# A change to a kernel

A Trainium2 kernel in Tile. Each change is traced through the code before it is run; then its result is given, and at the end why.

## The inputs

From the reference program:

~~~python
D_MODEL = 1024
BATCH = 1
SEQ = 512
DEPTH = 1
RET_HEADS = 4
RET_QK_DIM = 128
RET_V_DIM = 256
RET_CHUNK = 128
RET_QK_WIDTH = RET_HEADS * RET_QK_DIM
RET_V_WIDTH = RET_HEADS * RET_V_DIM
ROPE_BASE = 10000.0
SGU_GROUPS = 4
SGU_GROUP_DIM = 256
SGU_CHUNK = 128
SGU_WIDTH = SGU_GROUPS * SGU_GROUP_DIM
IN_WIDTHS = (RET_QK_WIDTH, RET_QK_WIDTH, RET_V_WIDTH, RET_V_WIDTH, SGU_WIDTH, SGU_WIDTH, D_MODEL, D_MODEL)
IN_WIDTH = 7168
IN_SPLITS = (512, 1024, 2048, 3072, 4096, 5120, 6144)
PEER_HEADS = 8
PEER_N_KEYS = 128
PEER_N_EXPERTS = PEER_N_KEYS * PEER_N_KEYS
PEER_KEY_DIM = 256
PEER_HALF = PEER_KEY_DIM // 2
PEER_TOPK = 16
PEER_TOKEN_BLOCK = 128
N_MOD = 6
EPS = 1e-6
_first_inputs = first_inputs
_narrow_inputs = first_inputs
DEPTH_2 = 2
CTX_LEN = 256
GRID_W = 64
BLOCK = 128
WINDOW = 128
NEG_INF = -1e30
H_A = 8
HKV_A = 2
G_A = H_A // HKV_A
HD_A = 64
SCALE_A = HD_A ** -0.5
H_B = 8
Q_LORA = 384
KV_LORA = 256
NOPE_B = 64
ROPE_B = 32
V_B = 64
W_C = 512
def setup_inputs(seed=0):
    out = dict(first_inputs(seed))
    for name, value in second_inputs(seed + 1).items():
        if name != "x":
            out[name + "_2"] = value
    return out
def setup_inputs(seed=0):
    import zlib
    import numpy as np
    out = dict(_drawn_inputs(seed))
    spreads = {}
    factors = {'c_2': 2.751,
     'ctx_2': 42.282,
     'c_ctx_2': 41.87,
     'b_mod_2': 8.0,
     'g_pre_2': 8.0,
     'g_post_2': 8.0,
     'sink_2': 8.0,
     'g_qa_2': 64.0,
     'w_qb_2': 37.139,
     'g_kva_2': 64.0,
     'w_kvb_2': 36.604,
     'conv_w_2': 2.753}
    for name, (base, spread) in spreads.items():
        noise = np.random.default_rng([zlib.crc32(name.encode()), seed]).standard_normal(out[name].shape)
        drawn = base * np.exp(spread * noise) if base else spread * noise
        out[name] = jnp.asarray(drawn.astype(out[name].dtype))
    for name, factor in factors.items():
        out[name] = (out[name] * factor).astype(out[name].dtype)
    return out
~~~

## The kernel

This version passes the check below. Parts that the changes do not touch are left out, as marked.

~~~python
from contextlib import ExitStack
import numpy as np
import concourse.bass as bass
import concourse.tile as tile
from concourse import mybir
F32 = mybir.dt.float32
F32R = mybir.dt.float32r
I32 = mybir.dt.int32
U32 = mybir.dt.uint32
AF = mybir.ActivationFunctionType
OP = mybir.AluOpType
AX = mybir.AxisListType
PSUM = bass.MemoryType.PSUM
T = 512
TC = 256
TX = T + TC
D = 1024
EPS = 1e-6
SA = 64 ** -0.5
SB = 96 ** -0.5
class Kern:
    def __init__(self, tc, a, out, dbg):
        self.tc, self.nc, self.a, self.out, self.dbg = tc, tc.nc, a, out, dbg
        self.es = ExitStack()
    def pool(self, name, bufs=1, space=None, scope=None):
        kw = {} if space is None else {"space": space}
        return (scope or self.es).enter_context(self.tc.tile_pool(name=name, bufs=bufs, **kw))
    def load(self, dst, src):
        self.nc.sync.dma_start(dst, src)
    def store(self, dst, src):
        self.nc.scalar.dma_start(dst, src)
    def mm3(self, ps, lh, ll, rh, rl, first, last):
        mm = self.nc.tensor.matmul
        mm(ps, lh, rh, start=first, stop=False)
        mm(ps, lh, rl, start=False, stop=False)
        mm(ps, ll, rh, start=False, stop=last)
    def chain(self, ps, pairs):
        n = len(pairs)
        for i, (lh, ll, rh, rl) in enumerate(pairs):
            self.mm3(ps, lh, ll, rh, rl, i == 0, i == n - 1)
    def fm(self, ps, w, c0, m, x, lo=0, hi=T):
        kc = w[0].shape[1]
        self.chain(ps, [(w[0][:, k, c0:c0 + m], w[1][:, k, c0:c0 + m], x[0][:, k, lo:hi], x[1][:, k, lo:hi])
                        for k in range(kc)])
    def tm(self, ps, w, c0, n, x, t0):
        kc = w[0].shape[1]
        self.chain(ps, [(x[0][:, k, t0:t0 + 128], x[1][:, k, t0:t0 + 128], w[0][:, k, c0:c0 + n], w[1][:, k, c0:c0 + n])
                        for k in range(kc)])
    def split(self, hi, lo, x, psum=False, pool=True):
        nc = self.nc
        nc.scalar.copy(hi, x)
# ... lines 52 to 62 stand in the diff
        nc, pool = self.nc, self.small
        i = pool.tile([128, n], I32, name=tag + "i", tag=tag + "i")
        y = pool.tile([128, n], F32, name=tag + "y", tag=tag + "y")
        t = pool.tile([128, n], F32, name=tag + "t", tag=tag + "t")
        nc.vector.tensor_scalar(out=i, in0=v.bitcast(I32), scalar1=1, scalar2=None, op0=OP.logical_shift_right)
        nc.vector.tensor_scalar(out=y.bitcast(I32), in0=i, scalar1=-1.0, scalar2=float(0x5F3759DF), op0=OP.mult, op1=OP.add)
        for _ in range(3):
            nc.vector.tensor_tensor(t, y, y, op=OP.mult)
            nc.vector.scalar_tensor_tensor(t, t, 0.5, v, op0=OP.mult, op1=OP.mult)
            nc.vector.scalar_tensor_tensor(y, t, 1.5, y, op0=OP.subtract, op1=OP.mult, reverse0=True)
        return y
    def col_stats(self, ps, srcs, nt):
        n = len(srcs)
        for k in range(n):
            for i in range(nt):
                self.nc.tensor.matmul(ps[:, i:i + 1], srcs[k][:, i * 128:(i + 1) * 128], self.ones,
                                      start=(k == 0 and i == 0), stop=(k == n - 1 and i == nt - 1))
    def bcast(self, ps, cols, nt):
        for i in range(nt):
            self.nc.tensor.matmul(ps[:, i * 128:(i + 1) * 128], cols[:, i:i + 1].to_broadcast([128, 128]), self.ident,
                                  start=True, stop=True)
    def rstd_of(self, ps, nt, dim):
        v = self.small.tile([128, nt], F32, name="var", tag="var%d" % nt)
        self.nc.vector.tensor_scalar(out=v, in0=ps[:, :nt], scalar1=1.0 / dim, scalar2=EPS, op0=OP.mult, op1=OP.add)
        return self.rsqrt(v, nt, "rs%d" % nt)
    def rstd_rows(self, x, kc, nt, sp, ps_fn, tags=("sqa", "sq")):
        nc, w = self.nc, nt * 128
        acc = sp.tile([128, w], F32, name="sqa", tag=tags[0], bufs=1)
        for k in range(kc):
# ... lines 92 to 99 left out
        y = self.rstd_of(sps, nt, kc * 128)
# ... lines 101 to 103 left out
    def norm_mod(self, x, kc, nt, h, gvec, shift, sp, ps_fn):
        nc, w = self.nc, nt * 128
        bps = self.rstd_rows([x[:, k, :] for k in range(kc)], kc, nt, sp, ps_fn)
        for k in range(kc):
# ... lines 108 to 119 left out
    def build(self):
# ... lines 121 to 128 left out
        self.ones = self.const.tile([128, 1], F32, name="ones")
        nc.vector.memset(self.ones, 1.0)
        self.mod = self.const.tile([128, 48], F32, name="mod")
        self.mods = [[self.const.tile([128, 24], F32, name="md%d%d" % (l, w)) for w in range(2)] for l in range(2)]
        self.gv = self.const.tile([128, 16], F32, name="gv")
        self.small = self.pool("small", 2)
        self.hp = self.pool("h")
        dr = self.pool("dr", space=bass.MemoryType.DRAM)
        self.hd = [dr.tile([128, 8, T], F32, name="hd%d" % g) for g in range(16)]
        self.gd = [dr.tile([128, 128, 32], F32, name="gd%d" % b) for b in range(16)]
        self.xd = [dr.tile([128, 8, T], F32, name="xd%d" % l) for l in range(2)]
        self.cd = [dr.tile([128, 6, 256], F32, name="cd%d" % l) for l in range(2)]
        self.h = self.hpair()
        with ExitStack() as s:
            xp = self.pool("x", scope=s)
            self.x = xp.tile([128, 8, T], F32, name="x")
            self.first_mixer()
            self.experts()
            self.first_out()
        self.second()
        self.es.close()
    def first_mixer(self):
        nc, a, x, h = self.nc, self.a, self.x, self.h
        v_, split = self.v_, self.split
        with ExitStack() as s1:
# ... lines 154 to 160 stand in the diff
            def mps():
                return pm.tile([128, 512], F32, name="mm", tag="mm")
            def stp():
                return pst.tile([128, 512], F32, name="st", tag="st")
            def gate_u(w, c, pool, tag):
                ps = mps()
                self.fm(ps, w, c * 128, 128, h)
                u = pool.tile([128, T], F32, name="u", tag=tag)
                nc.scalar.activation(out=u, in_=ps, func=AF.Tanh, scale=0.5)
                return u, ps
            def ada(sp, j0, j1, cb):
                scr = sp.tile([128, D], F32, name="scr", tag="scr", bufs=1)
                for j in range(j0, j1):
                    wa = wp.tile([128, 2, D], F32, name="wa", tag="wr", bufs=3)
                    self.load(wa, a["wada"][j].rearrange("p (i k) -> p i k", i=2))
                    for i in range(2):
                        self.matvec(wa[:, i, :], cb, scr, self.mod[:, 2 * j + i:2 * j + i + 1])
                sl = slice(2 * j0, 2 * j1)
                nc.vector.tensor_tensor(self.mod[:, sl], self.mod[:, sl], v_("b_ada")[:, sl], op=OP.add)
            def act_row(sp):
                cb = sp.tile([128, D], F32, name="cb")
                self.load(cb, a["c"].to_broadcast([128, D]))
                nc.scalar.activation(out=cb, in_=cb, func=AF.Silu)
                return cb
            with ExitStack() as s0:
                p0 = self.pool("p0", scope=s0)
# ... lines 187 to 193 left out
            with ExitStack() as s2:
                zp = self.pool("zp", scope=s2)
                z = (zp.tile([128, 8, T], F32R, name="zh"), zp.tile([128, 8, T], F32R, name="zl"))
                with ExitStack() as s3:
                    rp = self.pool("rp", scope=s3)
                    yps = self.pool("yps", 1, PSUM, s3)
# ... lines 200 to 203 left out
                    for hd in range(4):
# ... lines 205 to 208 left out
                        for c in range(2):
# ... lines 210 to 217 left out
                            qh = rp.tile([128, T], F32R, name="qh", tag="qh%d" % c, bufs=1)
                            ql = rp.tile([128, T], F32R, name="ql", tag="ql%d" % c, bufs=1)
                            split(qh, ql, t1)
                            qk.append((qh, ql))
                        (qh, ql), (kh, kl) = qk
# ... lines 223 to 231 left out
                        for j in range(4):
# ... lines 233 to 235 left out
                            self.mm3(ps[:, :wd], kh[:, js], kl[:, js], qh[:, j * 128:], ql[:, j * 128:], True, True)
# ... lines 237 to 241 left out
                            for c in range(2):
                                cs = slice(c * 128, (c + 1) * 128)
                                self.mm3(yp[c][:, j * 128:], vh[:, j, cs], vl[:, j, cs], smh[:, :wd], sml[:, :wd], j == 0, j == 3)
# ... lines 245 to 277 left out
                with ExitStack() as s3:
                    rp = self.pool("rq", 2, scope=s3)
                    pa = self.pool("pa", scope=s3)
# ... lines 281 to 290 left out
            with ExitStack() as s2:
                yp_ = self.pool("yg", scope=s2)
                y = (yp_.tile([128, 8, T], F32R, name="yh"), yp_.tile([128, 8, T], F32R, name="yl"))
                with ExitStack() as s3:
                    vp = self.pool("vn", scope=s3)
# ... lines 296 to 302 left out
                    lng = vp.tile([128, D], F32, name="lng")
                    self.load(lng, a["sgu_ln_g"].to_broadcast([128, D]))
                    lnb = vp.tile([128, D], F32, name="lnb")
                    self.load(lnb, a["sgu_ln_b"].to_broadcast([128, D]))
                    sv = [vp.tile([128, D], F32, name="sv%d" % n) for n in range(4)]
                    gp = self.pool("gu", 3, scope=s3)
# ... lines 309 to 344 left out
                with ExitStack() as s3:
                    rp = self.pool("rr", 2, scope=s3)
# ... lines 347 to 354 left out
                            nc.gpsimd.tensor_tensor(ma[:, 2 * j + c, :], ma[:, 2 * j + c, :], us[c], op=OP.add)
            mp = self.pool("mh", scope=s1)
            m = (mp.tile([128, 8, T], F32R, name="mh"), mp.tile([128, 8, T], F32R, name="ml"))
            for k in range(8):
                nc.scalar.activation(out=m[0][:, k, :], in_=ma[:, k, :], func=AF.Copy, scale=0.5)
                nc.vector.scalar_tensor_tensor(m[1][:, k, :], ma[:, k, :], 0.5, m[0][:, k, :].bitcast(F32),
                                               op0=OP.mult, op1=OP.subtract)
            xs = mp.tile([128, 8, T], F32, name="xs")
            self.load(xs, a["xT"])
            for j in range(4):
                w = next_w()
                for c in range(2):
                    ps = mps()
                    self.fm(ps, w, c * 128, 128, m)
                    k = 2 * j + c
                    nc.vector.scalar_tensor_tensor(x[:, k, :], ps, self.mod[:, 16 + k:17 + k], xs[:, k, :], op0=OP.mult, op1=OP.add)
            if "x1" in self.dbg:
                self.load(self.dbg["x1"], x)
    def experts(self):
        nc, a, x, h = self.nc, self.a, self.x, self.h
        with ExitStack() as s1:
            p0 = self.pool("p0b", scope=s1)
            pst = self.pool("pstb", 2, PSUM, s1)
            g = self.gv[:, 8:16]
            nc.vector.scalar_tensor_tensor(g, self.mod[:, 32:40], 1.0, self.v_("norm2_g"), op0=OP.add, op1=OP.mult)
# ... lines 380 to 389 stand in the diff
                    for i in range(2):
                        w = self.wget(ws, a["eu"][g * 8 + q * 2 + i].rearrange("p (k n) -> p k n", k=8), 8, 128)
                        ps = pu.tile([128, T], F32, name="u", tag="u")
                        self.fm(ps, w, 0, 128, h)
                        nc.scalar.activation(out=hb[:, i, :], in_=ps, func=AF.Gelu)
                    self.store(self.hd[g][:, 2 * q:2 * q + 2, :], hb)
        with ExitStack() as s1:
            vp = self.pool("vp", 2, scope=s1)
            pa = self.pool("pacc", 1, PSUM, s1)
            row = vp.tile([128, D], F32, name="row", tag="row", bufs=1)
            self.load(row, a["c2"].to_broadcast([128, D]))
            nc.scalar.activation(out=row, in_=row, func=AF.Silu)
            scr = vp.tile([128, D], F32, name="scr", tag="scr", bufs=1)
            todo = [(l, j) for l in range(2) for j in range(24)]
            acc = [pa.tile([128, T], F32, name="acc%d" % c) for c in range(8)]
            for g in range(16):
                gt = vp.tile([128, 16, 8, 32], F32, name="gt", tag="gt", bufs=2)
                for b in range(16):
                    self.load(gt[:, b], self.gd[b][:, g * 8:(g + 1) * 8, :])
                ht = vp.tile([128, 8, T], F32, name="ht", tag="ht", bufs=2)
                self.load(ht, self.hd[g])
                for q in range(8):
                    raw = vp.tile([128, D], F32, name="vr", tag="vr", bufs=4)
                    self.load(raw, a["ev"][g * 8 + q])
                    vh = vp.tile([128, D], F32R, name="vh", tag="vh")
                    vl = vp.tile([128, D], F32R, name="vl", tag="vl")
                    self.split(vh, vl, raw)
                    at = vp.tile([128, T], F32, name="at", tag="at")
# ... lines 418 to 422 left out
                    for c in range(8):
                        cs = slice(c * 128, (c + 1) * 128)
                        self.mm3(acc[c], vh[:, cs], vl[:, cs], ah, al, g == 0 and q == 0, g == 15 and q == 7)
                for l, j in todo[3 * g:3 * g + 3]:
                    wm = vp.tile([128, D], F32, name="wm", tag="wm", bufs=2)
                    self.load(wm, a["wmod"][l, j])
                    self.matvec(wm, row, scr, self.mods[l][0][:, j:j + 1])
# ... lines 430 to 446 left out
    def route(self, ws, pu):
        nc, a, h = self.nc, self.a, self.h
        with ExitStack() as s1:
            ip = self.pool("ip", scope=s1)
            pr = self.pool("pr", 1, PSUM, s1)
# ... lines 452 to 458 left out
            with ExitStack() as s2:
                rp = self.pool("r1", scope=s2)
                sk = rp.tile([128, 16, 128], F32, name="sk")
                self.load(sk, a["subT"])
                for q in range(16):
                    w = self.wget(ws, a["wq"][q].rearrange("p (k n) -> p k n", k=8), 8, 128)
                    ps = pu.tile([128, T], F32, name="uq", tag="u")
# ... lines 466 to 468 left out
                    sps = pr.tile([128, 4, 128], F32, name="sps", tag="sps", bufs=2)
# ... lines 470 to 476 left out
            with ExitStack() as s2:
                rp = self.pool("r2", scope=s2)
                idf = rp.tile([128, 4, 8, 2, 16], F32, name="idf")
                nc.vector.tensor_copy(idf, idx)
                for n in range(4):
# ... lines 482 to 496 left out
                    for w_ in range(2):
# ... lines 498 to 508 left out
                        kt = rp.tile([128, 8, 16], F32, name="kt", tag="kt", bufs=2)
                        nc.vector.tensor_reduce(out=kt, in_=oh, axis=AX.X, op=OP.add)
                        src.append(kt)
                    src.append(e)
                    tps = pr.tile([128, 3, 128], F32, name="tps", tag="tps", bufs=1)
# ... lines 514 to 516 left out
            with ExitStack() as s2:
                rp = self.pool("r3", 2, scope=s2)
# ... lines 519 to 522 left out
                for b in range(16):
                    stg = rp.tile([128, 128, 32], F32, name="stg", tag="stg")
                    for c in range(4):
# ... lines 526 to 531 left out
                        for q in range(2):
                            gps = pr.tile([128, 4, 128], F32, name="gps", tag="gps", bufs=2)
# ... lines 534 to 538 left out
    def first_out(self):
        nc, x = self.nc, self.x
        with ExitStack() as s:
            p0 = self.pool("n0", scope=s)
            pp = self.pool("n0p", 2, PSUM, s)
# ... lines 544 to 558 left out
    def win(self, ws, l, n):
        off = WOFF[l][n]
        k, w = WSHAPE[n]
        return self.wget(ws, self.a["w2"][off:off + 128 * k * w].rearrange("(p k n) -> p k n", p=128, k=k), k, w)
    def silu2(self, ws, l, name, sp, tag, bufs, mm, h, tq):
        nc = self.nc
        w = self.win(ws, l, name)
        ps = mm()
        self.fm(ps[:, :tq], w, 0, 128, h, 0, tq)
        u = sp.tile([128, tq], F32, name="sz", tag=tag, bufs=bufs)
        nc.scalar.activation(out=u, in_=ps[:, :tq], func=AF.Tanh, scale=0.5)
        nc.vector.scalar_tensor_tensor(u, u, 1.0, ps[:, :tq], op0=OP.add, op1=OP.mult)
        return u
# ... lines 572 to 592 left out
    def lat(self, ws, l, names, g, sp, mm, st, h, tq, dst, tags=("lr", "sqa", "sq")):
        nc, n = self.nc, len(names)
        raw = sp.tile([128, n, tq], F32, name="lr", tag=tags[0], bufs=1)
        for i, nm in enumerate(names):
# ... lines 597 to 599 left out
            nc.scalar.copy(raw[:, i, :], ps[:, :tq])
        bps = self.rstd_rows([raw[:, i, :] for i in range(n)], n, tq // 128, sp, st, tags[1:])
        for i in range(n):
            nc.vector.scalar_tensor_tensor(raw[:, i, :], raw[:, i, :], g[:, i:i + 1], bps, op0=OP.mult, op1=OP.mult)
            if dst is not None:
                self.split(dst[0][:, i, :], dst[1][:, i, :], raw[:, i, :])
        return raw
    def conv(self, ws, l, sp, mm, h, tq, yy):
        nc = self.nc
        for j in range(4):
# ... lines 610 to 615 left out
            cs = sp.tile([128, tq], F32, name="cs", tag="cs", bufs=2)
            nc.scalar.copy(cs, proj("cc"))
# ... lines 618 to 620 left out
            nc.vector.tensor_tensor(z[:, 1:tq + 1], cs, proj("uc"), op=OP.mult)
            nc.vector.tensor_scalar(out=cs, in0=z[:, 0:tq], scalar1=cw[:, 0:1], scalar2=None, op0=OP.mult)
            nc.vector.scalar_tensor_tensor(cs, z[:, 1:tq + 1], cw[:, 1:2], cs, op0=OP.mult, op1=OP.add)
            nc.vector.scalar_tensor_tensor(cs, z[:, 2:tq + 2], cw[:, 2:3], cs, op0=OP.mult, op1=OP.add)
            nc.vector.tensor_tensor(cs, cs, proj("bc"), op=OP.mult)
            sz = self.silu2(ws, l, "zc%d" % j, sp, "sz", 2, mm, h, tq)
            nc.gpsimd.tensor_tensor(cs, cs, sz, op=OP.mult)
            self.split(yy[:, 0, j, :], yy[:, 1, j, :], cs)
# ... lines 629 to 637 left out
            nc.vector.tensor_scalar(out=nb, in0=mx, scalar1=-scale, scalar2=sink, op0=OP.mult, op1=OP.min)
        p = sp.tile([128, w], F32, name="p", tag="p", bufs=2)
        sm = sm_.tile([128, 1], F32, name="sm", tag="sm", bufs=4)
        nc.scalar.activation(out=p, in_=ps[:, lo:hi], func=AF.Exp, bias=nb, scale=scale, accum_out=sm)
        if sink is not None:
            e = sm_.tile([128, 1], F32, name="es", tag="es", bufs=4)
            nc.scalar.activation(out=e, in_=sink, func=AF.Exp, bias=nb, scale=-1.0)
            nc.vector.tensor_tensor(sm, sm, e, op=OP.add)
        nc.vector.reciprocal(sm, sm)
        nc.vector.tensor_scalar(out=p, in0=p, scalar1=sm, scalar2=None, op0=OP.mult)
        n = w // 128
        i = 0
        while i < n:
            j = i + 1
            while j < n and j < i + 3 and slots[j] == slots[j - 1] + 1:
                j += 1
            t = tp()
            for b in range(i, j):
                nc.tensor.transpose(t[:, (b - i) * 128:(b - i + 1) * 128], p[:, b * 128:(b + 1) * 128], self.ident)
            tv = t[:, :(j - i) * 128].rearrange("p (b q) -> p b q", q=128)
            s = slice(slots[i], slots[i] + j - i)
            self.split(pt[0][:, s, t0:t0 + 128], pt[1][:, s, t0:t0 + 128], tv, psum=True)
            i = j
    def latent_attention(self, ws, l, sp, lp, mm, sc, tp, pv, h, tq, kv, nk, kr, yy):
        nc = self.nc
        nq, nb = tq // 128, nk // 128
        spans = [(0, T), (T, TX)] if nk == TX else [(0, nk)]
        ql = (sp.tile([128, 3, tq], F32R, name="qlh"), sp.tile([128, 3, tq], F32R, name="qll"))
        kts = [[sp.tile([96, nk], F32R, name="kt%d%d" % (i, j)) for j in range(2)] for i in range(2)]
        self.lat(ws, l, ["qlb0", "qlb1", "qlb2"], self.v_("g_qa_2")[:, 3 * l:3 * l + 3], lp, mm, sc, h, tq, ql,
                 ("pt0", "qh", "p"))
        for i in range(2):
            self.split(kts[i][0][64:96], kts[i][1][64:96], kr[64:96], pool=False)
        q2 = v = None
        for pr in range(4):
            if pr % 2 == 0:
                wv = self.win(ws, l, "vb%d" % (pr // 2))
                v = [sp.tile([128, nb, 256], F32R, name="v", tag="v%d" % i, bufs=1) for i in range(2)]
                for n in range(nb):
                    ps = mm()
                    self.tm(ps[:, :256], wv, 0, 256, kv, n * 128)
                    self.split(v[0][:, n, :], v[1][:, n, :], ps[:, :256], psum=True)
                if tq == T:
                    w = self.win(ws, l, "sw%d" % (pr // 2))
                    ps = mm()
                    self.fm(ps, w, 0, 128, ql)
                    q2 = sp.tile([128, T], F32, name="q2", tag="q2", bufs=1)
                    nc.vector.tensor_tensor(q2, ps, self.sinB, op=OP.mult)
            wk = self.win(ws, l, "kn%d" % pr)
            for lo, hi in spans:
                ps = mm()
                self.fm(ps[:, :hi - lo], wk, 0, 128, kv, lo, hi)
                for e in range(2):
                    self.split(kts[e][0][0:64, lo:hi], kts[e][1][0:64, lo:hi], ps[64 * e:64 * e + 64, :hi - lo], psum=True)
            w = self.win(ws, l, "qb%d" % pr)
            sz = self.silu2(ws, l, "zb%d" % pr, sp, "szb", 1, mm, h, tq)
            for e in range(2):
                kt = kts[e]
                ps = mm()
                self.fm(ps[:96, :tq], w, 96 * e, 96, ql, 0, tq)
                qh = sp.tile([96, tq], F32R, name="qh", tag="qh", bufs=1)
                qlo = sp.tile([96, tq], F32R, name="qlo", tag="qlo", bufs=1)
                if tq == T:
                    qf = sp.tile([96, tq], F32, name="qf", tag="qf", bufs=1)
                    nc.scalar.copy(qf[0:64], ps[0:64])
                    r = 32 * (2 * (pr % 2) + e)
                    nc.vector.tensor_tensor(qf[64:96], ps[64:96], self.cosB[64:96], op=OP.mult)
                    nc.vector.tensor_tensor(qf[64:96], qf[64:96], q2[r:r + 32], op=OP.add)
                    self.split(qh, qlo, qf)
                else:
                    self.split(qh, qlo, ps[:96, :tq], psum=True)
                r = slice(64 * e, 64 * e + 64)
                c0 = 128 * (pr % 2)
                for n0 in range(0, nq, 2):
                    pt = [sp.tile([128, nb, 256], F32R, name="pt", tag="pt%d" % i, bufs=1) for i in range(2)]
                    for n in (n0, n0 + 1):
                        qs = slice(n * 128, (n + 1) * 128)
                        ps = sc()
                        for lo, hi in spans:
                            self.mm3(ps[:, lo:hi], qh[:, qs], qlo[:, qs], kt[0][:, lo:hi], kt[1][:, lo:hi], True, True)
                        self.soft(sp, ps, 0, nk, SB, None, tp, pt, (n - n0) * 128, list(range(nb)))
                    o = pv()
                    self.chain(o, [(v[0][:, i, c0:c0 + 128], v[1][:, i, c0:c0 + 128], pt[0][:, i, :], pt[1][:, i, :])
                                   for i in range(nb)])
                    qs = slice(n0 * 128, n0 * 128 + 256)
                    nc.vector.tensor_tensor(sz[r, qs], o[r, :], sz[r, qs], op=OP.mult)
            self.split(yy[:, 0, pr, :], yy[:, 1, pr, :], sz)
    def rope_a(self, sp, ps, rf):
        nc = self.nc
        t2 = sp.tile([128, T], F32, name="t2", tag="t2", bufs=1)
        nc.vector.tensor_tensor(rf, ps, self.cosA, op=OP.mult)
        nc.vector.tensor_tensor(t2[0:64], ps[64:128], self.sinA[64:128], op=OP.mult)
        nc.vector.tensor_tensor(t2[64:128], ps[0:64], self.sinA[0:64], op=OP.mult)
        nc.gpsimd.tensor_tensor(rf, rf, t2, op=OP.add)
    def mask_keys(self, kz, lo, hi, rf):
        nc = self.nc
        for i in range(2):
            nc.scalar.activation(out=kz[i][0][:, lo:hi], in_=rf, func=AF.Copy, scale=self.m01[:, i:i + 1])
            nc.vector.scalar_tensor_tensor(kz[i][1][:, lo:hi], rf, self.m01[:, i:i + 1], kz[i][0][:, lo:hi].bitcast(F32),
                                           op0=OP.mult, op1=OP.subtract)
    def window_attention(self, ws, l, sp, mm, sc, tp, pv, h, tq, kz, va, yy):
        nc = self.nc
        nq = tq // 128
        loc = tq == T
        off = T if loc else 0
        vo = 4 if loc else 0
        for j in range(4):
            sz = self.silu2(ws, l, "za%d" % j, sp, "sza", 1, mm, h, tq)
            w = self.win(ws, l, "qa%d" % j)
            ps = mm()
            self.fm(ps[:, :tq], w, 0, 128, h, 0, tq)
            q = (sp.tile([128, tq], F32R, name="aqh", tag="aqh", bufs=1), sp.tile([128, tq], F32R, name="aql", tag="aql", bufs=1))
            if loc:
                rf = sp.tile([128, T], F32, name="rf", tag="rf", bufs=1)
                self.rope_a(sp, ps, rf)
                self.split(q[0], q[1], rf)
            else:
                self.split(q[0], q[1], ps[:, :tq], psum=True)
            for e in range(2):
                sink = self.nsink[:, 8 * l + j + 4 * e:8 * l + j + 4 * e + 1]
                r = slice(64 * e, 64 * e + 64)
                for n0 in range(0, nq, 2):
                    nbk = 6 if loc else 2
                    pt = [sp.tile([128, nbk, 256], F32R, name="pt", tag="pt%d" % i, bufs=1) for i in range(2)]
                    used = []
                    for n in (n0, n0 + 1):
                        qs = slice(n * 128, (n + 1) * 128)
                        blocks = [b for b in (n - 1, n, n + 1) if 0 <= b < 4] if loc else []
                        lo = off - 128 * len(blocks)
                        ps = sc()
                        if loc:
                            mm_ = nc.tensor.matmul
                            ks = slice(blocks[0] * 128, (blocks[-1] + 1) * 128)
                            mm_(ps[:, lo:T], q[0][:, qs], kz[e][0][:, ks], start=True, stop=False)
                            mm_(ps[:, lo:T], q[0][:, qs], kz[e][1][:, ks], start=False, stop=False)
                            mm_(ps[:, lo:T], q[1][:, qs], kz[e][0][:, ks], start=False, stop=False)
                            edge = ([(0, lo)] if n > 0 else []) + ([(1, T - 128)] if n < 3 else [])
                            for i, (mi, c) in enumerate(edge):
                                mm_(ps[:, c:c + 128], self.identr, self.bmask[:, mi, :], start=False, stop=i == len(edge) - 1)
                        self.mm3(ps[:, off:off + TC], q[0][:, qs], q[1][:, qs], kz[e][0][:, off:off + TC], kz[e][1][:, off:off + TC], True, True)
                        slots = blocks + [vo, vo + 1]
                        used.append(slots)
                        self.soft(sp, ps, lo, off + TC, SA, sink, tp, pt, (n - n0) * 128, slots)
# ... lines 781 to 784 left out
                    for i, (b, lo, hi) in enumerate(parts):
                        self.mm3(o[:, lo:hi], va[0][:, b, :], va[1][:, b, :], pt[0][:, b, lo:hi], pt[1][:, b, lo:hi],
                                 i == 0, i == len(parts) - 1)
                    qs = slice(n0 * 128, n0 * 128 + 256)
                    nc.vector.tensor_tensor(sz[r, qs], o[r, :], sz[r, qs], op=OP.mult)
            self.split(yy[:, 0, j, :], yy[:, 1, j, :], sz)
    def merge(self, ws, l, w_, mt, ot, sp, mm, h, tq, x, st):
# ... lines 792 to 796 left out
        for k in range(8):
# ... lines 798 to 800 left out
            nc.scalar.copy(ot[:, k, :], ps[:, :tq])
        bps = self.rstd_rows([ot[:, k, :] for k in range(8)], 8, tq // 128, sp, st)
        g = self.gv[:, 8:16]
        nc.vector.tensor_tensor(g, self.mods[l][w_][:, 16:24], self.v_("g_post_2")[:, 8 * l:8 * l + 8], op=OP.mult)
        for k in range(8):
            nc.vector.scalar_tensor_tensor(ot[:, k, :], ot[:, k, :], g[:, k:k + 1], bps, op0=OP.mult, op1=OP.mult)
            nc.gpsimd.tensor_tensor(x[:, k, :], x[:, k, :], ot[:, k, :], op=OP.add)
    def consts2(self, cst):
        nc, a = self.nc, self.a
        self.m01 = cst.tile([128, 2], F32, name="m01")
        self.load(self.m01, a["m01"])
        self.nsink = cst.tile([128, 16], F32, name="nsink")
        self.load(self.nsink, a["sink"].to_broadcast([128, 16]))
        nc.vector.tensor_scalar(out=self.nsink, in0=self.nsink, scalar1=-1.0, scalar2=None, op0=OP.mult)
    def context(self, ws, pu):
        nc, a = self.nc, self.a
        with ExitStack() as s1:
            cst = self.pool("ccst", scope=s1)
            self.consts2(cst)
            psc = self.pool("psc", 1, PSUM, s1)
            def mm():
                return pu.tile([128, T], F32, name="cm", tag="u")
            def sc():
                return psc.tile([128, T], F32, name="cs", tag="sc", bufs=2)
            def tp():
                return psc.tile([128, T], F32, name="ct", tag="tp", bufs=2)
            def pv():
                return psc.tile([128, T], F32, name="cv", tag="pv", bufs=1)[:, :256]
            with ExitStack() as s2:
                mp = self.pool("cmod", scope=s2)
                row = mp.tile([128, D], F32, name="row")
                self.load(row, a["cc2"].to_broadcast([128, D]))
                nc.scalar.activation(out=row, in_=row, func=AF.Silu)
                scr = mp.tile([128, D], F32, name="scr")
# ... lines 835 to 841 stand in the diff
            cp = self.pool("cp", scope=s1)
            x = cp.tile([128, 8, TC], F32, name="cx")
            self.load(x, a["ctxT"])
            for l in range(2):
                h = (cp.tile([128, 8, TC], F32R, name="ch", tag="ch"), cp.tile([128, 8, TC], F32R, name="cl", tag="cl"))
                m = self.mods[l][1]
                g = cp.tile([128, 8], F32, name="cg", tag="cg")
                nc.vector.scalar_tensor_tensor(g, m[:, 8:16], 1.0, self.v_("g_pre_2")[:, 8 * l:8 * l + 8], op0=OP.add, op1=OP.mult)
                with ExitStack() as s2:
                    np_ = self.pool("cn", scope=s2)
                    self.norm_mod(x, 8, 2, h, g, m[:, 0:8], np_, tp)
                with ExitStack() as s2:
                    sp = self.pool("csp", scope=s2)
                    kv = (sp.tile([128, 2, TC], F32R, name="ckh"), sp.tile([128, 2, TC], F32R, name="ckl"))
                    raw = self.lat(ws, l, ["kvlb0", "kvlb1"], self.v_("g_kva_2")[:, 2 * l:2 * l + 2], sp, mm, tp, h, TC, kv)
                    self.store(self.cd[l][:, 0:2, :], raw)
                    kr = sp.tile([128, TC], F32, name="ckr")
                    w = self.win(ws, l, "kr")
                    ps = mm()
                    self.fm(ps[:32, :TC], w, 0, 32, h, 0, TC)
                    nc.scalar.copy(kr[64:96], ps[0:32, :TC])
                    self.store(self.cd[l][64:96, 2, :], kr[64:96])
                    ka = sp.tile([128, TC], F32, name="cka")
                    w = self.win(ws, l, "ka")
                    ps = mm()
                    self.fm(ps[:, :TC], w, 0, 128, h, 0, TC)
                    nc.scalar.copy(ka, ps[:, :TC])
                    self.store(self.cd[l][:, 3, :], ka)
                    vf = sp.tile([128, 2, 128], F32, name="cvf")
                    w = self.win(ws, l, "va")
                    for n in range(2):
                        ps = mm()
                        self.tm(ps[:, :128], w, 0, 128, h, n * 128)
                        nc.scalar.copy(vf[:, n, :], ps[:, :128])
                    self.store(self.cd[l][:, 4, :], vf.rearrange("p n c -> p (n c)"))
                    if l == 1:
                        continue
                    mt = sp.tile([128, 8, TC], F32, name="cmt")
                    y = sp.tile([128, 2, 4, TC], F32R, name="cy", tag="cy", bufs=2)
                    self.conv(ws, l, sp, mm, h, TC, y)
                    self.gates(ws, l, 2, True, mt, y, sp, mm, h, TC)
                    y = sp.tile([128, 2, 4, TC], F32R, name="cy", tag="cy", bufs=2)
                    self.latent_attention(ws, l, sp, sp, mm, sc, tp, pv, h, TC, kv, TC, kr, y)
                    self.gates(ws, l, 1, False, mt, y, sp, mm, h, TC)
                    kz = [[sp.tile([128, TC], F32R, name="ckz%d%d" % (i, k)) for k in range(2)] for i in range(2)]
                    self.mask_keys(kz, 0, TC, ka)
                    va = (sp.tile([128, 2, 128], F32R, name="cvh"), sp.tile([128, 2, 128], F32R, name="cvl"))
                    self.split(va[0], va[1], vf)
                    y = sp.tile([128, 2, 4, TC], F32R, name="cy", tag="cy", bufs=2)
                    self.window_attention(ws, l, sp, mm, sc, tp, pv, h, TC, kz, va, y)
                    self.gates(ws, l, 0, False, mt, y, sp, mm, h, TC)
                    ot = sp.tile([128, 8, TC], F32, name="cot")
                    self.merge(ws, l, 1, mt, ot, sp, mm, h, TC, x, tp)
                    if "cl0" in self.dbg:
                        self.load(self.dbg["cl0"], x)
    def second(self):
        nc, a = self.nc, self.a
        cst = self.pool("cst2")
        self.consts2(cst)
        self.bmask = cst.tile([128, 2, 128], F32R, name="bmask")
        self.identr = cst.tile([128, 128], F32R, name="identr")
        with ExitStack() as s0:
            t = self.pool("bm", scope=s0).tile([128, 2, 128], F32, name="bm")
# ... lines 905 to 911 stand in the diff
        psc = self.pool("ps2", 2, PSUM)
        ptp = self.pool("pt2", 1, PSUM)
        ppv = self.pool("pv2", 1, PSUM)
        def mm():
            return pmm.tile([128, T], F32, name="mm", tag="mm")
        def sc():
            return psc.tile([128, 1024], F32, name="sc", tag="sc")
        def tp():
            return ptp.tile([128, T], F32, name="tp", tag="tp")
        def pv():
            return ppv.tile([128, T], F32, name="pv", tag="pv")[:, :256]
        for l in range(2):
            h = self.h
            mt = mp.tile([128, 8, T], F32, name="mt", tag="mt")
            yc = yp.tile([128, 2, 4, T], F32R, name="yy", tag="yy", bufs=2)
            with ExitStack() as s2:
                sp = self.pool("cv", scope=s2)
                self.conv(ws, l, sp, mm, h, T, yc)
            yb = yp.tile([128, 2, 4, T], F32R, name="yy", tag="yy", bufs=2)
            with ExitStack() as s2:
                sp = self.pool("bp", scope=s2)
                self.cosB = sp.tile([128, T], F32, name="cosB")
                self.load(self.cosB, a["cosB"])
                self.sinB = sp.tile([128, T], F32, name="sinB")
                self.load(self.sinB, a["sinB"])
                kv = (sp.tile([128, 2, TX], F32R, name="kvh"), sp.tile([128, 2, TX], F32R, name="kvl"))
                kr = sp.tile([128, TX], F32, name="kr")
                cx = sp.tile([128, 2, TC], F32, name="cx", tag="pt1", bufs=1)
# ... lines 940 to 942 left out
                self.lat(ws, l, ["kvlb0", "kvlb1"], self.v_("g_kva_2")[:, 2 * l:2 * l + 2], sp, mm, sc, h, T,
                         (kv[0][:, :, 0:T], kv[1][:, :, 0:T]), ("pt0", "qh", "p"))
# ... lines 945 to 954 left out
            with ExitStack() as s2:
                sp = self.pool("aa", scope=s2)
# ... lines 957 to 960 left out
                kz = [[sp.tile([128, TX], F32R, name="kz%d%d" % (i, k)) for k in range(2)] for i in range(2)]
                va = (sp.tile([128, 6, 128], F32R, name="vah"), sp.tile([128, 6, 128], F32R, name="val"))
                cx = sp.tile([128, 2, TC], F32, name="cx")
                self.load(cx, self.cd[l][:, 3:5, :])
                self.mask_keys(kz, T, TX, cx[:, 0, :])
                self.split(va[0][:, 4:6, :].rearrange("p n c -> p (n c)"), va[1][:, 4:6, :].rearrange("p n c -> p (n c)"), cx[:, 1, :])
# ... lines 967 to 971 left out
                self.mask_keys(kz, 0, T, rf)
                w = self.win(ws, l, "va")
                for n in range(4):
                    ps = mm()
                    self.tm(ps[:, :128], w, 0, 128, h, n * 128)
                    self.split(va[0][:, n, :], va[1][:, n, :], ps[:, :128], psum=True)
                self.window_attention(ws, l, sp, mm, sc, tp, pv, h, T, kz, va, ya)
            self.gates(ws, l, 1, False, mt, yb, mp, mm, h, T)
            self.gates(ws, l, 0, False, mt, ya, mp, mm, h, T)
            with ExitStack() as s2:
                sp = self.pool("op", scope=s2)
                x = sp.tile([128, 8, T], F32, name="xn")
                self.load(x, self.xd[l])
                ot = sp.tile([128, 8, T], F32, name="ot")
                self.merge(ws, l, 0, mt, ot, sp, mm, self.hpair(), T, x, sc)
# ... lines 987 to 1002 left out
WSHAPE = {"kvlb0": (8, 128), "kvlb1": (8, 128), "kr": (8, 64), "ka": (8, 128), "va": (8, 128)}
# ... lines 1004 to 1008 left out
for _j in range(4):
    for _n, _s in (("qb", (3, 192)), ("kn", (2, 128)), ("zb", (8, 128)), ("za", (8, 128)), ("qa", (8, 128)),
# ... lines 1011 to 1026 left out
def second_weights(i, l):
    wi, wq, wk = i["w_in_2"][l], i["w_qb_2"][l], i["w_kvb_2"][l]
    wb, wo = i["w_branch_2"][l], i["w_o_2"][l]
    names = ["qa", "ka", "va", "za", "qlb", "kvlb", "krb", "zb", "bc", "cc", "uc", "zc", "ga", "gb", "gc"]
# ... lines 1031 to 1048 left out
    for j in range(4):
        d["kn%d" % j] = w3[:, 2 * j:2 * j + 2, :64].reshape(256, 128)
        d["qb%d" % j] = q3[:, 2 * j:2 * j + 2].reshape(384, 192)
        d["zb%d" % j] = sec("zb")[:, 128 * j:128 * j + 128]
# ... lines 1053 to 1057 left out
    d["va"] = sec("va")
# ... lines 1059 to 1083 left out
def layout(inputs):
# ... lines 1085 to 1090 left out
    a["wada"] = i["w_ada"][0].T.reshape(24, 2, 128, D).transpose(0, 2, 1, 3).reshape(24, 128, 2 * D)
# ... lines 1092 to 1122 left out
    a["eu"] = i["peer_u"][0].reshape(128, 128, 8, 128).transpose(1, 3, 2, 0).reshape(128, 128, D)
    a["ev"] = i["peer_v"][0].reshape(128, 128, D).transpose(1, 0, 2)
# ... lines 1125 to 1129 left out
    a["ctxT"] = rowsT(i["ctx_2"][0], TC)
    a["c2"] = i["c_2"]
    a["cc2"] = i["c_ctx_2"].reshape(1, D)
    a["sink"] = i["sink_2"].reshape(1, 16)
    a["wmod"] = i["w_mod_2"].transpose(0, 2, 1).reshape(2, 24, 128, D)
    a["w2"] = np.concatenate(second_weights(i, 0) + second_weights(i, 1))
# ... lines 1136 to 1146 left out
def kernel(**inputs):
# ... lines 1148 to 1157 left out
    return np.ascontiguousarray(y.transpose(1, 0, 2).reshape(D, T).T.reshape(1, T, D))
~~~

## The check

Each version is built for the chip and then run in the instruction-level simulator with its race detector on. The run must end, and the outputs must be finite and agree with the reference within bounds. A version can fail by a data race, a semaphore race, a deadlock, NaN or inf, wrong values, a read of memory that it has not written, or a refusal by the build. The simulator fills memory that was never written with NaN and refuses most reads of bytes that still belong to an earlier tile. Tile gives a tile its slot at its first write; tiles of one tag take their slots in the order in which the code first writes them, while other ready work may be reordered; a deadlock over slots is found when the kernel is built.

## Change 1, to the kernel above

~~~diff
--- before.py
+++ after.py
@@ -52,11 +52,11 @@
         eng = nc.vector if psum or not pool else nc.gpsimd
         eng.tensor_tensor(lo, x, hi.bitcast(F32), op=OP.subtract)
     def wget(self, ws, src, kc, n):
-        wp, rb, sb = ws
-        raw = wp.tile([128, kc, n], F32, name="wr", tag="wr", bufs=rb)
+        wp, rb, sb, tg = ws
+        raw = wp.tile([128, kc, n], F32, name="wr" + tg, tag="wr" + tg, bufs=rb)
         self.load(raw, src)
-        wh = wp.tile([128, kc, n], F32R, name="wh", tag="wh", bufs=sb)
-        wl = wp.tile([128, kc, n], F32R, name="wl", tag="wl", bufs=sb)
+        wh = wp.tile([128, kc, n], F32R, name="wh" + tg, tag="wh" + tg, bufs=sb)
+        wl = wp.tile([128, kc, n], F32R, name="wl" + tg, tag="wl" + tg, bufs=sb)
         self.split(wh, wl, raw)
         return wh, wl
     def rsqrt(self, v, n, tag):
@@ -154,7 +154,7 @@
             wp = self.pool("w", scope=s1)
             pm = self.pool("pm", 4, PSUM, s1)
             pst = self.pool("pst", 2, PSUM, s1)
-            ws = (wp, 3, 2)
+            ws = (wp, 3, 2, "")
             nxt = iter(range(1000))
             def next_w():
                 return self.wget(ws, a["wA"][next(nxt)].rearrange("p (k n) -> p k n", k=8), 8, 256)
@@ -380,10 +380,14 @@
             self.norm_mod(x, 8, 4, h, g, self.mod[:, 24:32], p0, lambda: pst.tile([128, 512], F32, name="st", tag="st"))
         with ExitStack() as s1:
             up = self.pool("up", scope=s1)
-            ws = (up, 4, 2)
-            pu = self.pool("pu", 3, PSUM, s1)
-            self.route(ws, pu)
-            self.context(ws, pu)
+            ws = (up, 4, 2, "")
+            pu = self.pool("pu", 2, PSUM, s1)
+            cs = ExitStack()
+            wc = (self.pool("wc", scope=cs), 3, 2, "c")
+            pc = self.pool("pc", 1, PSUM, cs)
+            self.route(wc, pc)
+            self.context(wc, pc)
+            cs.close()
             for g in range(16):
                 for q in range(4):
                     hb = up.tile([128, 2, T], F32, name="hb", tag="hb", bufs=3)
@@ -835,7 +839,7 @@
                 for l in range(2):
                     n = 24 if l == 0 else 16
                     for j in range(n):
-                        wm = ws[0].tile([128, D], F32, name="wm", tag="wr", bufs=ws[1])
+                        wm = ws[0].tile([128, D], F32, name="wm", tag="wrc", bufs=ws[1])
                         self.load(wm, a["wmod"][l, j])
                         self.matvec(wm, row, scr, self.mods[l][1][:, j:j + 1])
                     self.mod_bias(l, 1, n)
@@ -905,7 +909,7 @@
             self.load(t, a["bmask"])
             nc.vector.tensor_copy(self.bmask, t)
             nc.vector.tensor_copy(self.identr, self.ident)
-        ws = (self.pool("w2"), 3, 2)
+        ws = (self.pool("w2"), 3, 2, "")
         yp = self.pool("y2")
         mp = self.pool("m2")
         pmm = self.pool("pm2", 2, PSUM)
~~~

### Trace

1. The diff, in order.
- `wget`: `ws` now has four fields; tags become `"wr" + tg`, `"wh" + tg`, `"wl" + tg`.
- `first_mixer`: `ws = (wp, 3, 2, "")`, so its tags stay `wr`, `wh`, `wl`.
- `experts`: `up` keeps 4 raw and 2+2 split buffers; `pu` goes from 3 PSUM buffers to 2. A new scope `cs` holds SBUF pool `wc` (3 raw, 2+2 split, suffix `c`) and PSUM pool `pc` (1 buffer). `route` and `context` use these, then `cs.close()`.
- `context`: the `wm` tile moves from tag `wr` to tag `wrc` in `ws[0]`, which is now `wc`.
- `second`: the tuple gets `""`.

2. Is every tuple four long where it is unpacked? The printed constructors are in `first_mixer`, `experts` (`ws`, `wc`) and `second`. `win` passes `ws` through to `wget`, and `context` reads only `ws[0]` and `ws[1]`. With `tg = "c"` the raw tag is `wrc`, exactly the string in the `wm` line, so three slots of 4096 bytes are shared. In `first_mixer`, `wa` still shares `wr`. The names agree.

3. PSUM banks. While `route` runs: `pu` tag `u` 2, `pc` tag `u` 1, `pr` with `sps` 2, `tps` 1, `gps` 2. The sum is 2+1+5 = 8. While `context` runs: 2+1, then `sc` 2, `tp` 2, `pv` 1, again 8. The Trainium skill's PSUM page gives 8 banks of 2 KiB per partition, and each tile is at most 512 fp32, one bank. It fits exactly, counting `pu` although nothing writes it yet. In the expert loop only `pu` is left, with 2.

4. Does one `u` slot in `pc` lock up? That needs code which writes a second `mm()` tile before the last reader of the first.
- `silu2`: one tile, read by Tanh and by `scalar_tensor_tensor`, both before the return.
- `conv`: `nc.scalar.copy(cs, proj("cc"))`, then `proj("uc")` is consumed by its multiply, then `proj("bc")` by its own; `silu2` comes after.
- `latent_attention` with `tq = 256`: the `v` loop splits `ps` before the next `n`; the `kn` tile is split for both `e` before `qb` writes; `silu2` finishes before `ps = mm()` in the `e` loop, whose split comes before the score matmuls.
- `window_attention`: `sz` first, then `ps`, split at once.
- `context`'s own `kr`, `ka`, `va` projections: each is copied before the next.
The bodies of `gates`, part of `merge` and part of `route` are left out. No printed line holds two such tiles at once.

5. Do the weight slots lock up? `wh`/`wl` have 2 slots and `wrc` 3. In `latent_attention` at `tq = 256`, `wv` is done before `wk`; then `w = self.win(... "qb")` stays live across `silu2`, which takes one more. That is two live pairs in two slots. The next `wget` is the following pair's, whose writes come after both are read. It closes, with no slot to spare.

6. SBUF. The change adds a pool beside `up` rather than replacing it. `wc`: raw 3 x 8 x 128 x 4 = 12288, `whc` 2 x 4096 = 8192, `wlc` 8192; sum 28672 bytes. That is large enough to need a total at the fullest point, `context` with `l = 0`.

7. Outer tiles, bytes per partition. `self.x` [128, 8, 512] F32: 16384. `self.h`, two [8, 512] parts as `fm` reads them: 32768. `up`: `wr` 4 x 4096 = 16384, `wh` 8192, `wl` 8192, `hb` 3 x 2 x 512 x 4 = 12288; sum 45056. `wc`: 28672. Subtotal 122880 (120 KiB). The small constants come on top.

8. `cp`: `cx` 8192, `ch` 8192, `cl` 8192; sum of these 24576, without the small `cg`.

9. `csp`, open until the end of the layer, one entry per tag:
- `ckh`+`ckl` 4096; `lr` 2048; `sqa` 1024; `sq` at least 1024; `ckr`, `cka`, `cvf` 3072. Running: 11264.
- `cmt` 8192; `cy` 2 x 8192 = 16384. Running: 35840.
- `conv`: `cs` 2048, `z` at least 258 x 4 = 1032, `sz` 2048. Running: 40968.
- Latent: `qlh`+`qll` 6144; `kt` four x 1024 = 4096; `pt0` is the larger of [2, 256] and the [3, 256] raw tile, 3072; `pt1` 2048; `qh`+`qlo` 2048; `v0`+`v1` 4096; `szb` 1024; `p` 2048. Running: 65544.
- Window: `ckz` four x 1024 = 4096; `cvh`+`cvl` 2048; `sza` 1024; `aqh`+`aql` 2048. Running: 74760.
- `cot` 8192. Total 82952, without whatever the unseen parts of `gates` and `merge` allocate.

10. Sum: 122880 + 24576 + 82952 = 230408 bytes, a floor. The Trainium skill's SBUF page gives 224 KiB (229376) active per partition and about 208 KiB (212992) usable after the descriptor scratch. The floor is about 17 KiB over the usable size, and over even the raw size. Without `wc` the same sum is 201736 bytes, about 197 KiB, which is under 208 and agrees with the earlier version building.

11. Could `up` be absent at that point, since its first tile is now written after `cs.close()`? Without its 45056 bytes the sum is 185352 and would fit. But `up` is entered on `s1` before `wc` and is still open when `wc`, `ccst`, `cp` and `csp` are stacked above it, and its slots are meant to be usable while `context` runs. The new `pu`/`pc` split to 2 and 1 counts the unused `pu` in the same way. The remaining doubt is whether an open pool reserves its tags before first use; no printed line settles it.

12. Ordering. `hd`, `gd` and `cd` DRAM tiles are written and read as before; `up` and `wc` are different memory, and tracked tiles get their waits from the scheduler. `wm` is loaded before `matvec` reads it. No race or unwritten read appears.

13. Forecast: names, PSUM banks and slot order hold. The 28 KiB of `wc` beside a still-open `up` pushes the `l = 0` context layer past the partition size on printed tiles alone, so the build should refuse the kernel for lack of SBUF before anything runs.

Verdict before the run: the build refuses it (chance of passing: 14 in 100).

### Result

The version was refused by the build.

~~~text
ValueError: Not enough space for pool "csp" with 86.0625 kb per partition, max_allocated=0 in MemoryType.SB. There was 60.28125 kb per partition left
  Pool allocated at kernel.py:27
  line 1159, in kernel: body(tc, a, out, {})
  line 999, in body: Kern(tc, a, out, dbg).build()
  line 149, in build: self.es.close()
~~~

## Trying a fix

Steps 6 to 10 found this fault: the message refuses "csp", which asks 86.0625 kb with 60.28125 kb left. Step 11's doubt is settled: open `up` counts. A repair must free 25.78125 kb while `wc` and `up` stay separate; surplus slots and `cot` can supply it.

~~~diff
--- before.py
+++ after.py
@@ -381,8 +381,8 @@
         with ExitStack() as s1:
             up = self.pool("up", scope=s1)
-            ws = (up, 4, 2, "")
+            ws = (up, 2, 2, "")
             pu = self.pool("pu", 2, PSUM, s1)
             cs = ExitStack()
-            wc = (self.pool("wc", scope=cs), 3, 2, "c")
+            wc = (self.pool("wc", scope=cs), 2, 2, "c")
             pc = self.pool("pc", 1, PSUM, cs)
             self.route(wc, pc)
@@ -391,5 +391,5 @@
             for g in range(16):
                 for q in range(4):
-                    hb = up.tile([128, 2, T], F32, name="hb", tag="hb", bufs=3)
+                    hb = up.tile([128, 2, T], F32, name="hb", tag="hb", bufs=1)
                     for i in range(2):
                         w = self.wget(ws, a["eu"][g * 8 + q * 2 + i].rearrange("p (k n) -> p k n", k=8), 8, 128)
@@ -895,5 +895,5 @@
                     self.window_attention(ws, l, sp, mm, sc, tp, pv, h, TC, kz, va, y)
                     self.gates(ws, l, 0, False, mt, y, sp, mm, h, TC)
-                    ot = sp.tile([128, 8, TC], F32, name="cot")
+                    ot = sp.tile([128, 8, TC], F32, name="cot", tag="cy", bufs=2)
                     self.merge(ws, l, 1, mt, ot, sp, mm, h, TC, x, tp)
                     if "cl0" in self.dbg:
~~~

The counts free 8 + 4 + 8 = 20 kb, leaving 80.28125; `cot` in a `cy` slot lowers "csp" to 78.0625, so about 2.2 kb stays free. Each raw tile is consumed before its slot returns, `hb` is stored before its next write, and every `y` has passed `gates` before `ot`. The main risk is a slot deadlock that the refusal hid: the left-out bodies of `gates` and `merge` may hold two tiles of the single `u` buffer in `pc`. Chance of passing: 80 in 100.

The patched version passed the check.

The run confirms the space cure; it was not run on a chip. Counting `up` is borne out: the `wc` and `cot` cuts alone free 12 kb. No `u` deadlock appeared. That "every `y` has passed `gates`" rests on the printed calls before `ot`; the body of `gates` is left out. The patch cures the fault and keeps both pools, but gives up raw prefetch slots, two `hb` buffers and the own slot of `cot`. No hunk was tested alone.

## Why change 1 failed

A pool must fit whole in what the open pools leave. The rule comes from the message, and the passing run bears it out for a pool whose tiles are not yet written: `up` counts while `context` runs, although its first tile is written after `cs.close()`. Before the change `route` and `context` drew their weight tiles from `up` itself, so one set of slots served them and the expert loop. Without the 28 KiB of `wc` the same `csp` lines would have had 2.21875 KiB to spare.

On a chip. The build refuses this version, so no program exists and nothing reaches a chip.

The trace in hindsight. The trace's forecast was right. Steps 6 to 10 decided it and hold. The floor for `csp`, 82952 bytes, lies 5176 below the reported size; step 9 said that it left out the unseen parts of `gates` and `merge`. Step 11 left open whether an open pool reserves its tags before first use. The space left fits the 144 KiB counted for the pools ahead of `csp`, plus under 4 KiB of small constants at 208 KiB usable, so `up` was counted, and the pass agrees: the patched version fits only with the 16 KiB freed inside `up`. The refusal says nothing about steps 4 and 5. The patched version keeps the PSUM split, the single `u` slot of `pc` and the two split slots, and it was built and ran without a deadlock.

To carry over. When a change opens a second weight pool beside one that stays open, add the whole new pool to the deepest pool stack under it, here `csp` at `l = 0`, counting open pools whose tiles are not yet written.
